# A change to a kernel

A Trainium2 kernel in raw Bass. Each change is traced through the code before it is run; then its result is given, and at the end why.

## The inputs

From the reference program:

~~~python
D_MODEL = 1024
BATCH = 1
SEQ = 512
DEPTH = 2
DEC_BATCH = 8
DEC_SEQ = 8
PAST_LEN = 4096
PAGE_SIZE = 128
N_EVEN = (DEPTH + 1) // 2
N_ODD = DEPTH // 2
HALF = D_MODEL // 2
MLSTM_HEADS = 4
MLSTM_HD = HALF // MLSTM_HEADS
RWKV_HD = 64
RWKV_HEADS = HALF // RWKV_HD
RWKV_W_LORA = 64
RWKV_A_LORA = 64
RWKV_G_LORA = 128
GLA_HEADS = 4
GLA_DK = HALF // 2 // GLA_HEADS
GLA_DV = HALF // GLA_HEADS
GLA_QK = GLA_HEADS * GLA_DK
GLA_GATE_RANK = 16
GLA_TAU = 16.0
S5_CH = HALF
S5_GROUP = 16
S5_GROUPS = S5_CH // S5_GROUP
S5_P = 64
D_FF = ((8 * D_MODEL // 3 + 255) // 256) * 256
CONV_W = 3
CHUNK = 64
EPS = 1e-6
RWKV_LN_EPS = 64e-5
M_INIT = -1e30
MLSTM_COLS = 4 * HALF + 2 * MLSTM_HEADS
RWKV_COLS = 3 * HALF + RWKV_W_LORA + RWKV_A_LORA + RWKV_G_LORA
EVEN_COLS = MLSTM_COLS + RWKV_COLS
GLA_COLS = 2 * GLA_QK + 2 * HALF + GLA_GATE_RANK
ODD_COLS = GLA_COLS + S5_CH
kernel_name = 'hybrid_mlstm_rwkv7_gla_s5_step'
~~~

The reference program's inputs, by name, type and shape:

~~~text
x_prompt: float32 [1, 512, 1024]
x_sample: float32 [8, 8, 1024]
state_mlstm_C: float32 [1, 8, 4, 128, 128]
state_mlstm_n: float32 [1, 8, 4, 128]
state_mlstm_m: float32 [1, 8, 4]
state_rwkv_S: float32 [1, 8, 8, 64, 64]
state_rwkv_shift: float32 [1, 8, 1792]
state_gla_S: float32 [1, 8, 4, 64, 128]
state_s5_re: float32 [1, 8, 32, 64]
state_s5_im: float32 [1, 8, 32, 64]
state_ffn_conv: float32 [2, 8, 2, 5632]
norm_mix: float32 [2, 1024]
norm_ffn: float32 [2, 1024]
norm_final: float32 [1024]
e_w_in: float32 [1, 1024, 3848]
e_b_if: float32 [1, 8]
e_mu: float32 [1, 1792]
e_w0: float32 [1, 512]
e_w_up: float32 [1, 64, 512]
e_a0: float32 [1, 512]
e_a_up: float32 [1, 64, 512]
e_g_up: float32 [1, 128, 512]
e_k_k: float32 [1, 512]
e_k_a: float32 [1, 512]
e_r_k: float32 [1, 512]
e_ln_m_g: float32 [1, 512]
e_ln_r_g: float32 [1, 512]
e_ln_r_b: float32 [1, 512]
e_w_out: float32 [1, 1024, 1024]
o_w_in: float32 [1, 1024, 2064]
o_a_up: float32 [1, 16, 256]
o_a_b: float32 [1, 256]
o_ln_g: float32 [1, 512]
o_lam_re: float32 [1, 32, 64]
o_lam_im: float32 [1, 32, 64]
o_log_step: float32 [1, 32]
o_b_re: float32 [1, 32, 64, 16]
o_b_im: float32 [1, 32, 64, 16]
o_c_re: float32 [1, 32, 16, 64]
o_c_im: float32 [1, 32, 16, 64]
o_d: float32 [1, 512]
o_w_glu: float32 [1, 512, 512]
o_w_out: float32 [1, 1024, 1024]
f_w_up: float32 [2, 1024, 5632]
f_conv_w: float32 [2, 3, 5632]
f_conv_b: float32 [2, 5632]
f_w_down: float32 [2, 2816, 1024]
~~~

## The kernel

This version passes the check below. Parts that the changes do not touch are left out, as marked.

~~~python
from contextlib import ExitStack
import numpy as np
import concourse.bass as bass
from concourse import mybir
from concourse.alu_op_type import AluOpType as ALU
F32 = mybir.dt.float32
ACT = mybir.ActivationFunctionType
AX = mybir.AxisListType
P = 128
D_MODEL, SEQ, DEC_BATCH, DEC_SEQ = 1024, 512, 8, 8
HALF = D_MODEL // 2
NSAMP = DEC_BATCH * DEC_SEQ
T = SEQ + NSAMP
TH = T // 2
KT = D_MODEL // P
D_FF = ((8 * D_MODEL // 3 + 255) // 256) * 256
FT = D_FF // P
NSEQ = 1 + DEC_BATCH
MH, MHD = 4, 128
RP, RHD = 4, 64
GH, GDK, GDV = 4, 64, 128
L = 128
LR = 64
NCH = SEQ // L
NCR = SEQ // LR
# ... lines 26 to 44 left out
CHUNK0 = {}
# ... lines 46 to 48 left out
    CHUNK0[_name] = _u
# ... lines 50 to 53 left out
AHEAD = FT - KT
USE = {}
# ... lines 56 to 58 left out
    USE[_name] = _u
# ... lines 60 to 91 left out
    s, tt = i[:, None], i[None]
# ... lines 93 to 114 left out
class Chain:
    def __init__(self, eng, sem):
        self.eng, self.sem, self.n, self.i, self.per = eng, sem, 0, None, 0
    def __call__(self, ins):
        ins.then_inc(self.sem, 1)
# ... lines 120 to 124 left out
    def loop(self, i, per, first=0):
        self.i, self.per, self.start = i, per, self.n
        self.n -= per * first
        self.first = first
    def end_loop(self, times):
        assert self.n + self.per * self.first - self.start == self.per, (self.n - self.start, self.per)
        self.n = self.start + self.per * times
        self.i = None
def program(nc, d, o):
    ctx = ExitStack()
    with ctx:
        def sb(name, *shape):
            return ctx.enter_context(nc.sbuf_tensor(name, list(shape), F32))
        def both(name, *shape):
            with nc.sbuf_tensor(name + "_r", list(shape), mybir.dt.float32r) as rounded:
                pass
            return sb(name, *shape), rounded
# ... lines 142 to 150 left out
        S = Sems()
        xT = sb("xT", P, KT, T)
        hT, hT_r = both("hT", P, KT, T)
        w_ring = sb("w_ring", P, 2, KT * P)
        dual, dual_r = both("dual", P, 5632)
# ... lines 156 to 162 stand in the diff
        R_EARLY, R_LATE = (0, FT * T), (15896, FT * T)
        with nc.sbuf_tensor("arena_r0", [P, R_EARLY[1]], mybir.dt.float32r) as arena_r0:
            with nc.sbuf_tensor("gap", [P, R_LATE[0] - R_EARLY[1]], F32):
                with nc.sbuf_tensor("arena_r1", [P, R_LATE[1]], mybir.dt.float32r) as arena_r1:
                    pass
        arena = sb("arena", P, NA)
# ... lines 169 to 173 left out
        def at(off, *shape, mem=None):
            n = int(np.prod(shape))
            assert off + n <= NA, (off, n)
            v = (arena if mem is None else mem)[:, off:off + n]
            if len(shape) == 1:
                return v
            names = [f"a{i}" for i in range(len(shape))]
            return v.rearrange(f"p ({' '.join(names)}) -> p {' '.join(names)}", **dict(zip(names[1:], shape[1:])))
# ... lines 182 to 195 left out
        def tt(eng, out, a, b, op):
            return eng.tensor_tensor(out, a, b, op)
        def stt(out, a, s, b, op0, op1):
            return nc.vector.scalar_tensor_tensor(out=out, in0=a, scalar=s, in1=b, op0=op0, op1=op1)
# ... lines 200 to 219 left out
        r_f, r_i, r_B, r_m, r_a, r_s, r_w, r_e = (rows[0:4, k, :] for k in range(8))
# ... lines 221 to 241 left out
        DUAL, ARENA = 0, 1
        def on(where, off, *shape):
            if where == DUAL:
                return at(off, *shape, mem=dual_r)
            r, base = (arena_r0, R_EARLY[0]) if off < R_LATE[0] else (arena_r1, R_LATE[0])
            assert off - base + int(np.prod(shape)) <= R_LATE[1]
            return at(off - base, *shape, mem=r)
        w_hi, w_lo = (on(DUAL, o, 2, KT * P) for o in (0, 2 * KT * P))
# ... lines 250 to 254 left out
        for name_, off in (("e_out", 4608), ("ffn0", 15896), ("o_in", 22848), ("o_out", 4608), ("ffn1", 15896)):
            H_HI[name_] = [on(ARENA, off + T * k, T) for k in range(KT)]
# ... lines 257 to 266 left out
        PF = at(X0 + 1536, 2, 4, 64)
# ... lines 268 to 270 left out
        Sr = at(W4 + 932, 4, 64)
        QT = at(W4 + 676, 4, 64)
        Gs = at(9216, 2, 4, 320)
# ... lines 274 to 280 stand in the diff
        act_hi = on(ARENA, 15896, FT, T)
        block = ctx.enter_context(nc.Block())
        WL = [S("w_landed0"), S("w_landed1")]
        FREE = [S("psum_free0"), S("psum_free1")]
        def all_free(eng, name, n):
            for s in range(2):
                eng.wait_ge(FREE[s], (USE[name] + n) // 2 + 1)
# ... lines 288 to 290 left out
        wad = at(10048, KT, GRANK)
# ... lines 292 to 332 left out
        UC, US = (at(17408 + 2048 * k, SG, NBP) for k in range(2))
# ... lines 334 to 341 left out
        def odd_sp(sp, stream, out):
            sp.wait_ge(S("proj_done"), USE["down0"] + 8)
# ... lines 344 to 353 left out
            sp.wait_ge(S("proj_done"), USE["o_in"] + O_TILES)
# ... lines 355 to 385 left out
            stream("o_out")
            sp.wait_ge(S("proj_done"), USE["ffn1"])
            sp.wait_ge(S("out_written"), 16 * 7)
# ... lines 389 to 396 stand in the diff
        FSPLIT = 11
        def input_matrices(E, chain, cs, tmp, done, k0, k1):
            n, tmp = cs.stop - cs.start, tmp[:, :, cs]
            for k in range(k0, k1):
                s = BL - 1 - k
                new, nsw = FZ[:, :, s, cs], fsw[:, k % 2, :, cs]
                if k == 0:
                    x, sw, r, i = BC4[:, 0, :, cs], BC4[:, 1, :, cs], wr, wis
                else:
                    x, sw, r, i = FZ[:, :, s + 1, cs], fsw[:, (k + 1) % 2, :, cs], lr, lis
# ... lines 407 to 436 left out
        def odd_pool(pool, chain):
            pool.wait_ge(S("s5_lam"), 1)
            pool.wait_ge(S("s5_bx_in"), 48)
            pool.wait_ge(S("proj_done"), USE["o_in"] + O_TILES)
# ... lines 441 to 446 left out
        def odd_pe(pe, norm, project, head_norm):
# ... lines 448 to 465 left out
            for c in range(NCH + 1):
                n, c0 = (L, L * c) if c < NCH else (NSAMP, SEQ)
# ... lines 468 to 571 left out
        def odd_act(act, A, chain, norm, evac, head_norm, split_h):
# ... lines 573 to 575 left out
            A(halves(adown), PP[2][0:GRANK, :, 0:TH], ACT.Copy).then_inc(S("ad_copied"), 1)
# ... lines 577 to 580 left out
            for t in range(2):
                chain(A(BC[:, t, :], BC[:, t, :], ACT.Exp, scale=-1.0))
                A(BC[:, t, :], BC[:, t, :], ACT.Ln, bias=1.0).then_inc(S("gl_sp"), 1)
# ... lines 584 to 610 left out
            for c in range(NCH + 1):
                n, c0 = (L, L * c) if c < NCH else (NSAMP, SEQ)
                act.wait_ge(S("gl_tok"), c + 1)
                A(vt[0:n].rearrange("p a b -> p (a b)"), bank(4)[0:n, :], ACT.Copy)
                A(kgt[0:n].rearrange("p a b -> p (a b)"), bank(5)[0:n, 0:256], ACT.Copy).then_inc(S("gl_tokc"), 1)
# ... lines 616 to 625 left out
            for b in range(8):
                act.wait_ge(S("s5_ft"), b + 1)
                A(FZT[:, 4 * b:4 * b + 4, :].rearrange("p a b -> p (a b)"), bank(b % 2), ACT.Copy).then_inc(
                    S("s5_ftc"), 1)
            for b in range(8):
                act.wait_ge(S("s5_k"), b + 1)
                A(Kb[:, 4 * b:4 * b + 4, :].rearrange("p a b -> p (a b)"), bank(2 + b % 2)[0:SC, :],
                  ACT.Copy).then_inc(S("s5_kc"), 1)
            act.wait_ge(S("M_in"), 16 * BL)
            for b in range(8):
                act.wait_ge(S("s5_z"), b + 1)
                A(ZZ[:, 0, 4 * b:4 * b + 4, :].rearrange("p a b -> p (a b)"), bank(4 + b % 2)[:, 0:4 * NB],
                  ACT.Copy).then_inc(S("s5_zc"), 1)
            for e, (b, (g0, g1)) in enumerate(zip(Y_BANKS, Y_GROUPS)):
                act.wait_ge(S("s5_y"), e + 1)
                A(Yb[:, g0:g1, :].rearrange("p a b -> p (a b)"), bank(b)[:, 0:(g1 - g0) * NB],
                  ACT.Copy).then_inc(S("s5_yc"), 1)
# ... lines 643 to 649 left out
        def odd_dve(dve, V, chain, norm_split, residual, head_norm, split_h):
# ... lines 651 to 675 left out
            def diffs(k):
# ... lines 677 to 681 left out
                tt(V, high, bh, ref, ALU.subtract).then_inc(S("gl_d"), 1)
# ... lines 683 to 693 left out
            for out, shift in ((t_s, 0.0), (t_c, np.pi / 2)):
# ... lines 695 to 700 left out
                ins = V.tensor_scalar(out, out, -3.1415925, None, ALU.max)
                if shift:
                    ins.then_inc(S("s5_ab"), 1)
# ... lines 704 to 763 left out
            dve.wait_ge(S("proj_done"), USE["o_in"] + O_TILES)
# ... lines 765 to 812 left out
            cs = slice(0, FSPLIT)
# ... lines 814 to 821 left out
            while n < NBP:
                c0, s0, c1, s1 = UC[:, :, 0:n], US[:, :, 0:n], UC[:, :, n:2 * n], US[:, :, n:2 * n]
# ... lines 824 to 871 left out
        def _(sp):
            def stream(name):
                c0 = CHUNK0[name]
                if name in RUNS:
                    t0, n = RUNS[name]
                    with sp.Fori(0, (n - 2) // 2) as i:
                        for s in range(2):
                            sp.wait_ge(S("w_split"), 2 * i + (c0 + s + 1))
                            sp.dma_start(w_ring[:, s, :], d["w"][bass.ds(2 * i + (t0 + 2 + s), 1)].rearrange(
                                "a p n -> p (a n)")).then_inc(WL[s], 16)
                    done = c0 + n
                else:
                    l = int(name[4:])
                    def load(e, i):
                        tile, j = e // 3, e % 3
                        k0, nk = DCH[j]
                        if i is None:
                            sp.wait_ge(S("w_split"), c0 + e - 1)
                            src = d["w_down"][8 * l + tile, :, k0 * P:(k0 + nk) * P]
                        else:
                            sp.wait_ge(S("w_split"), 6 * i + (c0 + e - 1))
                            src = d["w_down"][bass.ds(2 * i + (8 * l + tile), 1), :, k0 * P:(k0 + nk) * P].rearrange(
                                "a p n -> p (a n)")
                        sp.dma_start(w_ring[:, e % 2, 0:nk * P], src).then_inc(WL[e % 2], 16)
# ... lines 896 to 904 left out
                for s in range(2):
                    sp.wait_ge(S("w_split"), done + s - 1)
                    if nxt in RUNS:
                        sp.dma_start(w_ring[:, s, :], d["w"][RUNS[nxt][0] + s]).then_inc(WL[s], 16)
                    else:
                        k0, nk = DCH[s]
                        sp.dma_start(w_ring[:, s, 0:nk * P], d["w_down"][8 * int(nxt[4:]), :, k0 * P:(k0 + nk) * P]
                                     ).then_inc(WL[s], 16)
            nout = [0]
            def out(name, src):
                nout[0] += 16
                sp.dma_start(o[name], src).then_inc(S("out_written"), 16)
# ... lines 917 to 922 left out
            for s in range(2):
                sp.dma_start(w_ring[:, s, :], d["w"][s]).then_inc(WL[s], 16)
# ... lines 925 to 928 left out
            sp.dma_start(convp[:], d["convp"]).then_inc(S("e_small_in"), 16)
            stream("e_in")
            sp.wait_ge(S("proj_done"), E_TILES)
            sp.dma_start(Csf, d["C"]).then_inc(S("C_in"), 16)
            for s in range(2):
                sp.wait_ge(S(f"ext_free{s}"), 1 + 7)
# ... lines 935 to 944 left out
            sp.wait_ge(S("rk_st"), NCR + 1)
# ... lines 946 to 948 left out
            stream("e_out")
            sp.wait_ge(S("sS_written"), 16)
            sp.wait_ge(S("proj_done"), USE["ffn0"])
# ... lines 952 to 959 stand in the diff
                sp.wait_ge(S(n), 16)
            sp.wait_ge(S("out_written"), nout[0])
        @block.gpsimd
        def _(pool):
            G = nc.gpsimd
            chain = Chain(pool, S("pool_chain"))
            def split(w, hi, lo, sem):
                one = (bc(ones[:, 0:w.shape[1]], 2, w.shape[2]) if len(w.shape) == 3
                       else ones[:, 0:1].to_broadcast(list(w.shape)))
                chain(tt(G, hi, w, one, ALU.mult))
                tt(G, lo, w, hi, ALU.subtract).then_inc(sem, 1)
            def chunk(s, n=KT * P):
                split(w_ring[:, s, 0:n], w_hi[:, s, 0:n], w_lo[:, s, 0:n], S("w_split"))
            def project(name, first=0):
                with pool.Fori(first, RUNS[name][1] // 2) as i:
                    chain.loop(i, 2, first)
                    for s in range(2):
                        pool.wait_ge(WL[s], 16 * i + 16 * (CHUNK0[name] // 2 + 1))
# ... lines 978 to 985 stand in the diff
                        tile, j = e // 3, e % 3
                        pool.wait_ge(WL[e % 2], 48 * i + 16 * (CHUNK0[f"down{l}"] // 2 + e // 2 + 1))
                        if j == 1:
                            pool.wait_ge(S("proj_done"), 2 * i + (USE[f"down{l}"] + tile))
                        else:
                            pool.wait_ge(S("chunk_used"), 4 * i + (16 * l + 2 * tile + (j == 2) + 1))
                        chunk(e % 2, DCH[j][1] * P)
                    chain.end_loop(4)
# ... lines 994 to 997 left out
            for s in range(2):
                pool.wait_ge(WL[s], 16)
                chunk(s)
            project("e_in", 1)
            for p in range(RP):
                a, cum, em = (prep[:, k, p % 2, :] for k in (1, 2, 4))
                pool.wait_ge(S("rw_exp"), p + 1)
                pool.wait_ge(S("rw_k"), p + 1)
                tt(G, BK[:, p, 0, :], BK[:, p, 0, :], em, ALU.mult)
                tt(G, BK[:, p, 1, :], a, em, ALU.mult)
# ... lines 1008 to 1014 stand in the diff
            split(wad, wad_hi, wad_lo, S("small_split"))
            project("o_in")
# ... lines 1017 to 1023 stand in the diff
            def norm(n):
                for k in range(KT):
                    pe.wait_ge(S("sq_ready"), 8 * n + k + 1)
                    for a in range(2):
                        last = mm(PP[3][:, a, 0:TH], ones, sq[:, k % 2, a * TH:(a + 1) * TH], k == 0, k == KT - 1)
                    last.then_inc(S("sq_used"), 1)
            def project(name):
                n = RUNS[name][1]
                for s in range(2):
                    pe.wait_ge(S("w_split"), CHUNK0[name] + s + 1)
                    pe.wait_ge(FREE[s], USE[name] // 2 + 1)
                    for k in range(KT):
                        if s == 0:
                            pe.wait_ge(S("h_lo"), 8 * SPLIT[name] + k + 1)
                        c = slice(k * P, (k + 1) * P)
                        for a in range(2):
                            h = slice(a * TH, (a + 1) * TH)
                            last = mm3(PP[s][:, a, 0:TH], w_hi[:, s, c], w_lo[:, s, c],
                                       H_HI[name][k][:, h], hT_r[:, k, h], k == 0, k == KT - 1)
                    last.then_inc(S("proj_done"), 1)
                with pe.Fori(1, n // 2) as i:
                    for s in range(2):
                        pe.wait_ge(S("w_split"), 2 * i + (CHUNK0[name] + s + 1))
                        pe.wait_ge(FREE[s], i + (USE[name] // 2 + 1))
                        for a in range(2):
                            h = slice(a * TH, (a + 1) * TH)
                            for k in range(KT):
                                c = slice(k * P, (k + 1) * P)
                                last = mm3(PP[s][:, a, 0:TH], w_hi[:, s, c], w_lo[:, s, c],
                                           H_HI[name][k][:, h], hT_r[:, k, h], k == 0, k == KT - 1)
                        last.then_inc(S("proj_done"), 1)
            def down(l):
                c0 = CHUNK0[f"down{l}"]
                with pe.Fori(0, 4) as i:
                    for s in range(2):
                        pe.wait_ge(FREE[s], i + (USE[f"down{l}"] // 2 + 1))
                        for j, (k0, nk) in enumerate(DCH):
                            c = (3 * s + j) % 2
                            pe.wait_ge(S("w_split"), 6 * i + (c0 + 3 * s + j + 1))
                            pe.wait_ge(S("act_lo"), FT * l + (AHEAD if k0 + nk <= AHEAD else FT if k0 + nk == FT
                                                              else k0 + nk))
                            for a in range(2):
                                h = slice(a * TH, (a + 1) * TH)
                                for k in range(k0, k0 + nk):
                                    b = slice((k - k0) * P, (k - k0 + 1) * P)
                                    last = mm3(PP[s][:, a, 0:TH], w_hi[:, c, b], w_lo[:, c, b],
                                               act_hi[:, (k + KT) % FT, h], act_lo[:, k, h], k == 0,
                                               k == FT - 1)
                            last.then_inc(S("proj_done" if j == 2 else "chunk_used"), 1)
            def head_norm(nm, src, sqs, avg, mean=True):
                if mean:
                    for h in range(4):
                        pe.wait_ge(S("hn_src"), HN[nm] + h + 1)
                        for a in range(2):
                            last = mm(PP[h][:, a, 0:TH], avg, src[:, h, a * TH:(a + 1) * TH])
                        last.then_inc(S("hn_mean"), 1)
                for h in range(4):
                    pe.wait_ge(S("hn_sq"), HN[nm] + h + 1)
                    for a in range(2):
                        last = mm(PP[h][:, a, 0:TH], avg, sqs[:, h, a * TH:(a + 1) * TH])
# ... lines 1084 to 1090 stand in the diff
                    if h >= 2:
                        pe.wait_ge(S("ml_qh"), h - 1)
                    for a in range(2):
                        last = mm(PP[h % 2][:, a, 0:TH], sel[:, h, :], r_s[:, a * TH:(a + 1) * TH])
                    last.then_inc(S("ml_bcast"), 1)
                for h in range(MH):
                    mm(bank(4)[:, 12 * h:12 * h + 12], sel[:, h, :], r_dec[:, 0:12])
# ... lines 1098 to 1104 stand in the diff
                    cols = slice(c0, c0 + n)
                    if c:
                        pe.wait_ge(S("ml_att"), c)
                    for h in range(MH):
                        mm(bank(0)[0:n, h * n:(h + 1) * n], zm[:, 4 + h, cols], zm[:, h, cols])
                    for h in range(MH):
# ... lines 1111 to 1115 left out
                    for h in range(MH):
                        nc.tensor.transpose(bank(2)[0:n, h * P:(h + 1) * P], zm[:, 8 + h, cols], ident)
                    for h in range(MH):
# ... lines 1119 to 1125 left out
                    for h in range(MH):
# ... lines 1127 to 1138 left out
                        last = mm(den, col4(h, P), qn[:, h, 0:n], False, h == MH - 1)
                    last.then_inc(S("ml_nd"), 1)
                    if c < NCH:
                        for h in range(MH):
# ... lines 1143 to 1153 left out
                            last.then_inc(S("ml_supd"), 1)
                pe.wait_ge(S("ml_den"), 1)
                pe.wait_ge(S("ml_sst"), 11)
# ... lines 1157 to 1163 stand in the diff
                    pe.wait_ge(S("rw_kksq"), p + 1)
                    for a in range(2):
                        last = mm(PP[0][64:72, a, 0:TH], col8(p), AR[:, p, 1, a * TH:(a + 1) * TH], p == 0,
# ... lines 1167 to 1242 left out
                def seq_r1(c):
                    g = c % 2
                    pe.wait_ge(S("rk_tokc"), 2 * c + 2)
                    pe.wait_ge(S("rk_st"), c + 1 if c < NCR else NCR + 1)
                    if c == NCR:
                        pe.wait_ge(S("rS_in"), 16)
                        pe.wait_ge(S("rk_uc"), c)
                        for p in range(RP):
                            for r in rows2():
                                for j in range(8):
# ... lines 1253 to 1259 stand in the diff
                    for p in range(RP):
                        for r in rows2():
                            out = bank(5)[r, 64 * p:64 * p + 64]
                            if c < NCR:
# ... lines 1264 to 1267 left out
                    last.then_inc(S("rk_r1"), 1)
                def seq_u(c):
                    pe.wait_ge(S("rk_r1c"), c + 1 if c < NCR else NCR + 2)
                    for q in range(2):
                        pe.wait_ge(S(f"rk_lc{q}"), 6 * c + (6 if c < NCR else 3))
# ... lines 1273 to 1328 left out
                pe.wait_ge(S("rk_yc"), NCR + 1)
# ... lines 1330 to 1361 left out
        def _(act):
            A = nc.scalar.activation
            chain = Chain(act, S("act_chain"))
            def norm(n):
                for k in range(KT):
                    if n == 0:
                        act.wait_ge(S(f"x_in{k // 4}"), 16 * (1 + k // 4))
                    else:
                        act.wait_ge(FREE[k % 2], USE[ADDS[n - 1]] // 2 + k // 2 + 2)
# ... lines 1371 to 1375 left out
                A(rstd[:, :], rstd[:, :], ACT.Exp, scale=-0.5).then_inc(S("rstd_ready"), 1)
            def split_h(name):
                q = SPLIT[name]
                for k in range(KT):
                    if name[1:] == "_out":
                        act.wait_ge(S("ycat"), (0 if name == "e_out" else 8) + k + 1)
                    else:
                        act.wait_ge(S("h_ready"), 8 * {"e_in": 0, "ffn0": 1, "o_in": 2, "ffn1": 3}[name] + k + 1)
                    A(H_HI[name][k], hT[:, k, :], ACT.Copy).then_inc(S("h_hi"), 1)
            def evac(name, j0, n, func, dst, scale=1.0):
                with act.Fori(0, n // 2) as i:
                    for s in range(2):
                        act.wait_ge(S("proj_done"), 2 * i + (USE[name] + j0 + s + 1))
                        out = dst[:, bass.ds(2 * i + s, 1), :].rearrange("p a n -> p (a n)")
                        A(halves(out), pair(s), func, scale=scale).then_inc(FREE[s], 1)
            def to_ext(s, lead):
                e = ext[:, s, :]
                A(e[:, lead:lead + TH], PP[s][:, 0, 0:TH], ACT.Copy)
                A(e[:, lead + TH:lead + SEQ], PP[s][:, 1, 0:SEQ - TH], ACT.Copy)
                samp = e[:, lead + SEQ:lead + SEQ + (8 + lead) * 8].rearrange("p (j n) -> p j n", j=8)
                return A(samp[:, :, lead:lead + 8],
                         PP[s][:, 1, SEQ - TH:TH].rearrange("p (j n) -> p j n", j=8), ACT.Copy)
            def head_norm(nm, src, sqs, n, eps, mean=True):
                for h in range(4):
                    act.wait_ge(S("hn_xc" if mean else "hn_src"), HN[nm] + h + 1)
                    A(sqs[:, h, :], src[:, h, :], ACT.Square).then_inc(S("hn_sq"), 1)
                for h in range(4):
                    act.wait_ge(S("hn_var"), HN[nm] + h + 1)
                    ins = A(halves(sqs[:, h, :]), pair(h), ACT.Ln, scale=1.0 / n, bias=eps)
                chain(ins)
# ... lines 1406 to 1429 stand in the diff
            act.wait_ge(S("gates_done"), 1)
            A(halves(r_i), PP[2][0:4, :, 0:TH], ACT.Identity, bias=v_("b_if", rows=4))
# ... lines 1432 to 1438 stand in the diff
            evac("e_in", 12, 4, ACT.Sigmoid, zm[:, 12:16, :])
            with act.Fori(0, 7) as i:
                for s in range(2):
                    act.wait_ge(S("proj_done"), 2 * i + (16 + s + 1))
                    act.wait_ge(S(f"ext_free{s}"), i + 1)
                    to_ext(s, 1).then_inc(FREE[s], 1)
            act.wait_ge(S("ml_rows"), 1)
            for r in (r_s, r_w, r_dec[:, 0:12]):
                A(r, r, ACT.Exp).then_inc(S("ml_exps"), 1)
            A(r_e, r_m, ACT.Exp, scale=-1.0).then_inc(S("ml_exps"), 1)
            for c in range(NCH + 1):
                n, c0 = (L, L * c) if c < NCH else (NSAMP, SEQ)
# ... lines 1451 to 1454 left out
                A(zm[:, 4:8, c0:c0 + n], bank(4)[:, 0:4 * n].rearrange("p (h n) -> p h n", h=4), ACT.Copy)
                A(r_s[:, c0:c0 + n], bank(5)[0:4, 0:n], ACT.Abs).then_inc(S("ml_outc"), 1)
# ... lines 1457 to 1466 left out
            for q, p in enumerate((1, 2, 3, 0)):
                act.wait_ge(S("rw_gate"), q + 1)
                A(halves(hT[:, 4 + p, :]), pair(p), ACT.Copy).then_inc(S("rw_gatec"), 1)
            for p in range(RP):
# ... lines 1471 to 1476 left out
                for q, b in ((0, "w0"), (1, "a0")):
                    A(halves(prep[:, q, p % 2, :]), pair(2 * (p % 2) + q), ACT.Sigmoid,
                      bias=v_(b, p)).then_inc(S("rw_sig"), 1)
                act.wait_ge(S("rw_cum"), p + 1)
                A(prep[:, 4, p % 2, :], prep[:, 2, p % 2, :], ACT.Exp, scale=-1.0)
                A(prep[:, 2, p % 2, :], prep[:, 2, p % 2, :], ACT.Exp)
# ... lines 1483 to 1491 stand in the diff
                A(U, bank(5)[:, 256:512].rearrange("p (a b) -> p a b", a=4), ACT.Copy).then_inc(S("rk_uc"), 1)
            def y_copy(c):
                act.wait_ge(S("rk_y"), c + 1)
                A(yr[:, :, LR * c:LR * c + LR], bank(6)[:, 0:256].rearrange("p (a b) -> p a b", a=4),
                  ACT.Copy).then_inc(S("rk_yc"), 1)
            act.wait_ge(S("rw_prep"), 4)
            act.wait_ge(S("rw_pool"), 4)
            for c in range(NCR + 1):
                if c >= 2:
                    act.wait_ge(S("rk_s"), c - 1)
                for q in range(2):
                    act.wait_ge(S("rk_tok"), 2 * c + q + 1)
                    A(tok[:, c % 2, 2 * q:2 * q + 2, :, :].rearrange("p a b c -> p (a b c)"), bank(4)[:, 0:384],
                      ACT.Copy).then_inc(S("rk_tokc"), 1)
# ... lines 1506 to 1524 left out
        def _(dve):
# ... lines 1526 to 1534 left out
            def low(name, k):
                dve.wait_ge(S("h_hi"), 8 * SPLIT[name] + k + 1)
                tt(V, hT_r[:, k, :], hT[:, k, :], H_HI[name][k], ALU.subtract).then_inc(S("h_lo"), 1)
# ... lines 1538 to 1544 left out
            def split_h(name):
                for k in range(KT):
                    low(name, k)
            def residual(name):
                with dve.Fori(0, 4) as i:
                    for s in range(2):
                        dve.wait_ge(S("proj_done"), 2 * i + (USE[name] + s + 1))
                        x = xT[:, bass.ds(2 * i + s, 1), :].rearrange("p a n -> p (a n)")
                        tt(V, halves(x), pair(s), halves(x), ALU.add).then_inc(FREE[s], 1)
            def head_norm(nm, src, sqs, n, mean=True):
                if mean:
                    for h in range(4):
                        dve.wait_ge(S("hn_mean"), HN[nm] + h + 1)
                        stt(halves(src[:, h, :]), pair(h), -1.0 / n, halves(src[:, h, :]), ALU.mult,
                            ALU.add).then_inc(S("hn_xc"), 1)
# ... lines 1560 to 1615 stand in the diff
                sf, si = r_a[:, 0:64], r_s[:, 0:64]
                chain(V.tensor_copy(sf, r_f[:, SEQ:T]))
                chain(V.tensor_copy(si, r_i[:, SEQ:T]))
# ... lines 1619 to 1624 left out
                chain(tt(V, r_i, r_i, r_B, ALU.subtract))
                chain(tt(V, r_a, r_B, r_m, ALU.subtract))
# ... lines 1627 to 1642 left out
            def token_shift():
                dve.wait_ge(S("e_small_in"), 80)
                chain(V.memset(ext[:, :, 0:1], 0.0))
                for s in range(2):
                    dve.sem_inc(S(f"ext_free{s}"), 1)
                tmp = sq
                with dve.Fori(0, 7) as i:
                    chain.loop(i, 4)
                    for s in range(2):
                        dve.wait_ge(FREE[s], i + (8 + 2))
                        e = ext[:, s, :]
                        samp = e[:, 1 + SEQ:1 + SEQ + 72].rearrange("p (j n) -> p j n", j=8)
                        k = 2 * i + s
                        sin = shin[:, bass.ds(k, 1), :].rearrange("p a n -> p (a n)")
                        so = shout[:, bass.ds(k, 1), :].rearrange("p a n -> p (a n)")
                        mu = vec[:, bass.ds(k + VEC["mu"], 1)]
                        z = zr[:, bass.ds(k, 1), :].rearrange("p a n -> p (a n)")
                        chain(V.tensor_copy(samp[:, :, 0], sin))
                        d1 = tmp[:, s, :]
                        tt(V, d1[:, 0:SEQ], e[:, 0:SEQ], e[:, 1:SEQ + 1], ALU.subtract)
                        chain(tt(V, d1[:, SEQ:T].rearrange("p (j n) -> p j n", j=8), samp[:, :, 0:8],
                                 samp[:, :, 1:9], ALU.subtract))
                        stt(z[:, 0:SEQ], d1[:, 0:SEQ], mu, e[:, 1:SEQ + 1], ALU.mult, ALU.add)
                        stt(z[:, SEQ:T].rearrange("p (j n) -> p j n", j=8),
                            d1[:, SEQ:T].rearrange("p (j n) -> p j n", j=8), mu, samp[:, :, 1:9], ALU.mult,
                            ALU.add).then_inc(S("shifted"), 1)
                        V.tensor_copy(so[:, 0:1], e[:, SEQ:SEQ + 1])
                        V.tensor_copy(so[:, 1:9], samp[:, :, 8]).then_inc(S(f"ext_free{s}"), 1)
                    chain.end_loop(7)
            def mlstm():
                for h in range(MH):
# ... lines 1674 to 1680 stand in the diff
                V.memset(vaug[:, :, 128:129], 1.0)
                chain(V.memset(Cst, 0.0))
                for c in range(NCH + 1):
                    n, c0 = (L, L * c) if c < NCH else (NSAMP, SEQ)
# ... lines 1685 to 1692 left out
                    q = qh[:, :, c0:c0 + n]
# ... lines 1694 to 1706 left out
                    if c < NCH:
                        tt(V, ktok, kp, bc(wlc[:, c, :], 2, 128), ALU.mult).then_inc(S("ml_tokc"), 1)
                        dve.wait_ge(S("ml_upd"), c + 1)
                        for h in range(MH):
                            last = stt(Cst[:, h, :], Cst[:, h, :], decb[:, h, c:c + 1],
# ... lines 1712 to 1714 left out
                    else:
                        vt.then_inc(S("ml_tokc"), 1)
                        chain(tt(V, wlm[0:64], bc(wlc[0:64, c, :], 2, 8), bc(seqmask[0:64, :], 1, 4), ALU.mult))
                        for h in range(MH):
# ... lines 1719 to 1724 left out
                        for g in range(11):
                            e0, e1 = 3 * g, min(3 * g + 3, 32)
                            dve.wait_ge(S("ml_supd"), g + 1)
# ... lines 1728 to 1734 stand in the diff
                head_norm("mn", zm[:, 4:8, :], zm[:, 8:12, :], MHD)
                dve.wait_ge(S("sC_written"), 16)
                for h in range(MH):
                    stt(hT[:, h, :], zm[:, 4 + h, :], v_("ln_m_g", h), zm[:, 12 + h, :], ALU.mult,
                        ALU.mult).then_inc(S("ycat"), 1)
            def rwkv_prep():
# ... lines 1741 to 1755 left out
                for p in range(RP):
# ... lines 1757 to 1760 left out
                    tt(V, ex, cum, ld, ALU.subtract).then_inc(S("rw_cum"), 1)
# ... lines 1762 to 1770 left out
                    stt(kk, kk, -1.0, ex, ALU.mult, ALU.mult).then_inc(S("rw_prep"), 1)
            def rwkv():
# ... lines 1773 to 1781 left out
                def level(c, k):
                    top = 5 if c < NCR else 2
                    for q in range(2):
# ... lines 1785 to 1790 left out
                        else:
                            dst = new[:, :, 1, :] if k < top else PF[:, c % 2, 2 * q:2 * q + 2, :]
# ... lines 1793 to 1811 left out
                dve.wait_ge(S("rk_uc"), NCR + 1)
# ... lines 1813 to 1827 left out
                dve.wait_ge(S("rk_yc"), NCR + 1)
# ... lines 1829 to 1833 left out
            for s in range(2):
                dve.sem_inc(FREE[s], 1)
# ... lines 1836 to 1861 left out
def host_arrays(x_prompt, x_sample, state_mlstm_C, state_mlstm_n, state_mlstm_m, state_rwkv_S, state_rwkv_shift,
# ... lines 1863 to 1896 left out
    cs = np.stack([_pairs(state_ffn_conv[k].reshape(16, -1)) for k in range(2)])
# ... lines 1898 to 1920 left out
def _tokens(y):
    y = y.transpose(1, 0, 2).reshape(D_MODEL, T).T
    return y[:SEQ].reshape(1, SEQ, D_MODEL), y[SEQ:].reshape(DEC_BATCH, DEC_SEQ, D_MODEL)
# ... lines 1924 to 1934 left out
def _conv(c):
    return c.reshape(P, FT, 2, NSEQ, 2).transpose(3, 4, 2, 1, 0).reshape(NSEQ, 2, 2 * D_FF)
def kernel(**inputs):
# ... lines 1938 to 1944 stand in the diff
    r = run(nc, [{f"in_{k}": v for k, v in ins.items()}], core_ids=[0]).results[0]
    r = {k: r[f"out_{k}"] for k in OUT}
    p, s = _even_states(r)
# ... lines 1948 to 1954 left out
~~~

## The check

Each version is built for the chip and then run in the instruction-level simulator with its race detector on. The run must end, and the outputs must be finite and agree with the reference within bounds. A version can fail by a data race, a semaphore race, a deadlock, NaN or inf, wrong values, a read of memory that it has not written, or a refusal by the build. The simulator fills memory that was never written with NaN and refuses most reads of bytes that still belong to an earlier tile.

## Change 1, to the kernel above

~~~diff
--- before.py
+++ after.py
@@ -156,7 +156,9 @@
         cst = sb("cst", P, NCONST)
         vec = sb("vec", P, NVEC)
         convp = sb("convp", P, 2, CONVC)
-        ext = sb("ext", P, 2, 2 + SEQ + 10 * DEC_BATCH)
+        ext = sb("ext", P, 2, 2 + SEQ + 10 * DEC_BATCH + 8)
+        NCV = 2 + SEQ + 10 * DEC_BATCH
+        cv = sb("cv", P, 2, 2, NCV)
         rstd = sb("rstd", P, T)
         sq = sb("sq", P, 2, T)
         NA = 28632
@@ -274,7 +276,6 @@
         SS = at(9216 + 2560, 4, 8, 64)
         UVm = dring[:, 0:4096].rearrange("p (a q j n) -> p a q j n", a=2, q=4, j=8)
         actv = at(0, FT, T)
-        cv = at(12672, 3, T)
         convin = at(14400, 2 * FT, 16)
         convout = at(15104, 2 * FT, 18)
         act_lo = on(ARENA, 0, FT, T)
@@ -389,8 +390,7 @@
             sp.dma_start(convin, d["conv_state"][1]).then_inc(S("convin_in"), 16)
             stream("ffn1")
             stream("down1")
-            for s in range(2):
-                sp.wait_ge(S(f"ext_free{s}"), 1 + 7 + 2 * FT)
+            sp.wait_ge(S("conv_out"), 4 * FT)
             out("conv1", convout)
             sp.wait_ge(S("h_ready"), 40)
             out("y", hT[:])
@@ -952,8 +952,7 @@
             sp.dma_start(convin, d["conv_state"][0]).then_inc(S("convin_in"), 16)
             stream("ffn0")
             stream("down0")
-            for s in range(2):
-                sp.wait_ge(S(f"ext_free{s}"), 1 + 7 + FT)
+            sp.wait_ge(S("conv_out"), 2 * FT)
             out("conv0", convout)
             odd_sp(sp, stream, out)
             for n in ("sC_written", "sS_written", "sG_written"):
@@ -978,8 +977,37 @@
                         pool.wait_ge(S("proj_done"), 2 * i + (USE[name] + s - 1))
                         chunk(s)
                     chain.end_loop(RUNS[name][1] // 2 - first)
+            def ffn(l):
+                name = f"ffn{l}"
+                for s in range(2):
+                    pool.wait_ge(WL[s], 16 * (CHUNK0[name] // 2 + 1))
+                    pool.wait_ge(S("proj_done"), USE[name] + s - 1)
+                    chunk(s)
+                for s in range(2):
+                    pool.wait_ge(S(f"ext_free{s}"), 1 + 7 + FT * l)
+                G.memset(ext[:, :, 0:2], 0.0)
+                pool.wait_ge(S("convin_in"), 16 * (l + 1))
+                def state_in(t):
+                    i, s = t // 2, t % 2
+                    pool.wait_ge(S(f"ext_free{s}"), 1 + 7 + FT * l + i)
+                    samp = ext[:, s, 2 + SEQ:NCV].rearrange("p (j n) -> p j n", j=8)
+                    G.tensor_copy(samp[:, :, 0:2], convin[:, t, :].rearrange("p (j n) -> p j n", j=8)).then_inc(
+                        S("conv_in"), 1)
+                def state_out(t):
+                    i, s = t // 2, t % 2
+                    pool.wait_ge(FREE[s], i + (USE[name] // 2 + 2))
+                    last2 = ext[:, s, SEQ:NCV + 8].rearrange("p (j n) -> p j n", j=9)[:, :, 0:2]
+                    G.tensor_copy(convout[:, t, :].rearrange("p (j n) -> p j n", j=9), last2).then_inc(
+                        S("conv_out"), 1)
+                state_in(0)
+                state_in(1)
+                for t in range(2 * FT):
+                    state_out(t)
+                    if t + 2 < 2 * FT:
+                        state_in(t + 2)
             def down(l):
                 pool.wait_ge(S("proj_done"), USE[f"down{l}"] - 1)
+                pool.wait_ge(S("w_split"), CHUNK0[f"down{l}"])
                 with pool.Fori(0, 4) as i:
                     chain.loop(i, 6)
                     for e in range(6):
@@ -1008,7 +1036,7 @@
                 tt(G, AR[:, p, 1, :], zr[:, p, :], cum, ALU.mult).then_inc(S("rw_pool"), 1)
             pool.wait_ge(S("rs_st"), 1)
             project("e_out")
-            project("ffn0")
+            ffn(0)
             down(0)
             pool.wait_ge(S("chunk_used"), 17)
             pool.wait_ge(S("o_small_in"), 32)
@@ -1017,7 +1045,7 @@
             odd_pool(pool, chain)
             pool.wait_ge(S("s5_y"), len(Y_BANKS))
             project("o_out")
-            project("ffn1")
+            ffn(1)
             down(1)
         @block.tensor
         def _(pe):
@@ -1084,7 +1112,7 @@
                     last.then_inc(S("hn_var"), 1)
             def mlstm():
                 pe.wait_ge(S("consts_in"), 16)
-                pe.wait_ge(S("ml_exps"), 4)
+                pe.wait_ge(S("ml_exps"), 5)
                 pe.wait_ge(FREE[0], USE["e_out"] // 2 + 1)
                 pe.wait_ge(FREE[1], USE["e_out"] // 2 + 1)
                 for h in range(MH):
@@ -1098,7 +1126,7 @@
                 for c in range(NCH + 1):
                     n = L if c < NCH else NSAMP
                     last = mm(bank(4)[0:n, 48 + 4 * c:52 + 4 * c], r_w[:, L * c:L * c + n], ident[0:4, 0:4])
-                last.then_inc(S("ml_small"), 1)
+                last.then_inc(S("ml_bcast"), 1)
                 pe.wait_ge(S("ml_qh"), 4)
                 for c in range(NCH + 1):
                     n, c0 = (L, L * c) if c < NCH else (NSAMP, SEQ)
@@ -1157,7 +1185,7 @@
                 for h in range(MH):
                     for a in range(2):
                         last = mm(PP[h][:, a, 0:TH], sel[:, h, :], r_s[:, a * TH:(a + 1) * TH])
-                    last.then_inc(S("ml_emt"), 1)
+                    last.then_inc(S("ml_bcast"), 1)
                 head_norm("mn", zm[:, 4:8, :], zm[:, 8:12, :], ones)
             def rwkv():
                 for p in range(RP):
@@ -1253,7 +1281,7 @@
                                     e = SEQ + 8 * j
                                     last = mm(bank(5)[r, 64 * p + 8 * j:64 * p + 8 * j + 8], SS[r, p, j, :],
                                               AR[r, p, 0, e:e + 8])
-                        last.then_inc(S("rs_qt"), 1)
+                        last.then_inc(S("rk_r1"), 1)
                         pe.wait_ge(S("rk_r1c"), NCR + 1)
                     elif c:
                         pe.wait_ge(S("rk_uc"), c)
@@ -1406,24 +1434,44 @@
                 for h in range(4):
                     A(sqs[:, h, :], sqs[:, h, :], ACT.Exp, scale=-0.5).then_inc(S("hn_std"), 1)
             def ffn(l):
-                base = USE[f"ffn{l}"]
-                for first, end in ((0, AHEAD), (AHEAD, FT)):
-                    with act.Fori(first, end) as i:
-                        for s in range(2):
-                            act.wait_ge(S("proj_done"), 2 * i + (base + s + 1))
-                            act.wait_ge(S(f"ext_free{s}"), i + (1 + 7 + FT * l))
-                            to_ext(s, 2).then_inc(FREE[s], 1)
-                        act.wait_ge(S("gate_conv"), i + (1 + FT * l))
-                        A(cv[:, 2, :], cv[:, 1, :], ACT.Silu).then_inc(S("silu_done"), 1)
-                        if end == AHEAD:
-                            act.wait_ge(S("act_ready"), i + (1 + FT * l))
-                            src, dst = (v[:, bass.ds(i + o, 1), :].rearrange("p a n -> p (a n)")
-                                        for v, o in ((actv, 0), (act_hi, KT)))
-                            A(dst, src, ACT.Copy).then_inc(S("act_hi"), 1)
+                name = f"ffn{l}"
+                base, c0 = USE[name], CHUNK0[name]
+                def weight_hi(t):
+                    act.wait_ge(WL[t % 2], 16 * ((c0 + t) // 2 + 1))
+                    act.wait_ge(S("proj_done"), base + t - 1)
+                    A(w_hi[:, t % 2, :], w_ring[:, t % 2, :], ACT.Copy).then_inc(S("w_hi"), 1)
+                def silu(i):
+                    act.wait_ge(S("ext_free1"), 1 + 7 + FT * l + i + 1)
+                    g = cv[:, i % 2, 1, :]
+                    A(g, g, ACT.Silu).then_inc(S("silu_done"), 1)
+                def hi(i):
+                    act.wait_ge(S("act_ready"), i + (1 + FT * l))
+                    A(act_hi[:, (i + KT) % FT, :], actv[:, i, :], ACT.Copy).then_inc(S("act_hi"), 1)
+                for i in range(FT):
+                    for s in range(2):
+                        t = 2 * i + s
+                        if t + 2 < 2 * FT:
+                            weight_hi(t + 2)
+                        act.wait_ge(S("proj_done"), base + t + 1)
+                        act.wait_ge(S(f"ext_free{s}"), 1 + 7 + FT * l + i)
+                        if 2 * FT * l + t >= 2:
+                            act.wait_ge(S("conv_out"), 2 * FT * l + t - 1)
+                        to_ext(s, 2).then_inc(FREE[s], 1)
+                        act.wait_ge(FREE[s], base // 2 + i + 2)
+                        act.wait_ge(S("conv_in"), 2 * FT * l + t + 1)
+                        if FT * l + i >= 2:
+                            act.wait_ge(S("act_ready"), FT * l + i - 1)
+                        p0 = 8 * i + 4 * s
+                        A(cv[:, i % 2, s, 0:NCV - 2], ext[:, s, 0:NCV - 2], ACT.Identity, bias=convp[:, l, p0 + 3:p0 + 4],
+                          scale=convp[:, l, p0:p0 + 1]).then_inc(S("tap0"), 1)
+                        if s == 0 and i:
+                            silu(i - 1)
+                        if s == 1 and 0 < i <= AHEAD:
+                            hi(i - 1)
+                silu(FT - 1)
                 act.wait_ge(S("proj_done"), base + 2 * FT)
                 for k in range(AHEAD, FT):
-                    act.wait_ge(S("act_ready"), k + 1 + FT * l)
-                    A(act_hi[:, k - AHEAD, :], actv[:, k, :], ACT.Copy).then_inc(S("act_hi"), 1)
+                    hi(k)
             norm(0)
             split_h("e_in")
             act.wait_ge(S("x_in1"), 32)
@@ -1432,7 +1480,7 @@
             chain(A(halves(r_f), PP[2][32:36, :, 0:TH], ACT.Identity, bias=v_("b_if", rows=4, r0=32)))
             chain(A(r_B, r_f, ACT.Abs))
             chain(A(r_B, r_B, ACT.Exp, scale=-1.0))
-            A(r_B, r_B, ACT.Ln, bias=1.0).then_inc(S("ml_softplus"), 1)
+            A(r_B, r_B, ACT.Ln, bias=1.0).then_inc(S("ml_exps"), 1)
             evac("e_in", 0, 4, ACT.Copy, zm[:, 0:4, :])
             evac("e_in", 4, 4, ACT.Copy, zm[:, 4:8, :], MHD ** -0.5)
             evac("e_in", 8, 4, ACT.Copy, zm[:, 8:12, :])
@@ -1483,9 +1531,9 @@
                 A(prep[:, 3, p % 2, :], prep[:, 3, p % 2, :], ACT.Exp).then_inc(S("rw_exp"), 1)
             def r1_copy(c):
                 if c == NCR:
-                    act.wait_ge(S("rs_qt"), 1)
+                    act.wait_ge(S("rk_r1"), NCR + 1)
                     A(QT, bank(5)[:, 0:256].rearrange("p (a b) -> p a b", a=4), ACT.Copy).then_inc(S("rk_r1c"), 1)
-                act.wait_ge(S("rk_r1"), c + 1)
+                act.wait_ge(S("rk_r1"), c + 1 if c < NCR else NCR + 2)
                 A(R1, bank(5)[:, 0:256].rearrange("p (a b) -> p a b", a=4), ACT.Copy).then_inc(S("rk_r1c"), 1)
             def u_copy(c):
                 act.wait_ge(S("rk_u"), c + 1)
@@ -1560,56 +1608,47 @@
                 for h in range(4):
                     dve.wait_ge(S("hn_std"), HN[nm] + h + 1)
                     chain(tt(V, src[:, h, :], src[:, h, :], sqs[:, h, :], ALU.mult))
-            def conv_pair(l, i):
-                base = USE[f"ffn{l}"] // 2
-                for s in range(2):
-                    dve.wait_ge(FREE[s], i + (base + 2))
-                    e = ext[:, s, :]
-                    samp = e[:, 2 + SEQ:2 + SEQ + 80].rearrange("p (j n) -> p j n", j=8)
-                    par = convp[:, l, :].rearrange("p (t s k) -> p t s k", s=2, k=4)[
-                        :, bass.ds(i, 1), s, :].rearrange("p a k -> p (a k)")
-                    cin = convin.rearrange("p (t s) k -> p t s k", s=2)[:, bass.ds(i, 1), s, :].rearrange(
-                        "p a k -> p (a k)").rearrange("p (j n) -> p j n", j=8)
-                    cout = convout.rearrange("p (t s) k -> p t s k", s=2)[:, bass.ds(i, 1), s, :].rearrange(
-                        "p a k -> p (a k)")
-                    chain(V.tensor_copy(samp[:, :, 0:2], cin))
-                    c = cv[:, s, :]
-                    cs = c[:, SEQ:T].rearrange("p (j n) -> p j n", j=8)
-                    V.tensor_scalar(c[:, 0:SEQ], e[:, 0:SEQ], par[:, 0:1], par[:, 3:4], ALU.mult, ALU.add)
-                    chain(V.tensor_scalar(cs, samp[:, :, 0:8], par[:, 0:1], par[:, 3:4], ALU.mult, ALU.add))
-                    for k in (1, 2):
-                        stt(c[:, 0:SEQ], e[:, k:k + SEQ], par[:, k:k + 1], c[:, 0:SEQ], ALU.mult, ALU.add)
-                        ins = stt(cs, samp[:, :, k:k + 8], par[:, k:k + 1], cs, ALU.mult, ALU.add)
-                        if k == 1 or s == 0:
-                            chain(ins)
-                        else:
-                            ins.then_inc(S("gate_conv"), 1)
-                    V.tensor_copy(cout[:, 0:2], e[:, SEQ:SEQ + 2])
-                    V.tensor_copy(cout[:, 2:18].rearrange("p (j n) -> p j n", j=8),
-                                  samp[:, :, 8:10]).then_inc(S(f"ext_free{s}"), 1)
-                dve.wait_ge(S("silu_done"), i + (1 + FT * l))
-                out = actv[:, bass.ds(i, 1), :].rearrange("p a n -> p (a n)")
-                tt(V, out, cv[:, 0, :], cv[:, 2, :], ALU.mult).then_inc(S("act_ready"), 1)
             def ffn(l):
-                chain(V.memset(ext[:, :, 0:2], 0.0))
-                dve.wait_ge(S("convin_in"), 16 * (l + 1))
-                for first, end in ((0, AHEAD), (AHEAD, FT)):
-                    with dve.Fori(first, end) as i:
-                        chain.loop(i, 7, first)
-                        conv_pair(l, i)
-                        if end == AHEAD:
-                            dve.wait_ge(S("act_hi"), i + (1 + FT * l))
-                            lo, x, hi = (v[:, bass.ds(i + o, 1), :].rearrange("p a n -> p (a n)")
-                                         for v, o in ((act_lo, 0), (actv, 0), (act_hi, KT)))
-                            tt(V, lo, x, hi, ALU.subtract).then_inc(S("act_lo"), 1)
-                        chain.end_loop(end - first)
+                name = f"ffn{l}"
+                def weight_lo(t):
+                    dve.wait_ge(S("w_hi"), (2 * FT - 2) * l + t - 1)
+                    b = t % 2
+                    tt(V, w_lo[:, b, :], w_ring[:, b, :], w_hi[:, b, :], ALU.subtract).then_inc(S("w_split"), 1)
+                def gated(i):
+                    dve.wait_ge(S("silu_done"), i + (1 + FT * l))
+                    dve.wait_ge(S("ext_free0"), 1 + 7 + FT * l + i + 1)
+                    x, g = cv[:, i % 2, 0, :], cv[:, i % 2, 1, :]
+                    tt(V, actv[:, i, 0:SEQ], x[:, 0:SEQ], g[:, 0:SEQ], ALU.mult)
+                    xs, gs = (v[:, 2 + SEQ:NCV].rearrange("p (j n) -> p j n", j=8)[:, :, 0:8] for v in (x, g))
+                    tt(V, actv[:, i, SEQ:T].rearrange("p (j n) -> p j n", j=8), xs, gs, ALU.mult).then_inc(
+                        S("act_ready"), 1)
+                def lo(i):
+                    dve.wait_ge(S("act_hi"), i + (1 + FT * l))
+                    tt(V, act_lo[:, i, :], actv[:, i, :], act_hi[:, (i + KT) % FT, :],
+                       ALU.subtract).then_inc(S("act_lo"), 1)
+                n = NCV - 2
+                dve.wait_ge(S("w_split"), CHUNK0[name] + 2)
+                for i in range(FT):
+                    for s in range(2):
+                        t = 2 * i + s
+                        if t + 2 < 2 * FT:
+                            weight_lo(t + 2)
+                        e, c, p0 = ext[:, s, :], cv[:, i % 2, s, 0:n], 8 * i + 4 * s
+                        dve.wait_ge(S("tap0"), 2 * FT * l + t + 1)
+                        stt(c, e[:, 1:1 + n], convp[:, l, p0 + 1:p0 + 2], c, ALU.mult, ALU.add).then_inc(S("tap1"), 1)
+                        if s == 0 and i:
+                            gated(i - 1)
+                        if s == 1 and 0 < i <= AHEAD:
+                            lo(i - 1)
+                        dve.wait_ge(S("tap1"), 2 * FT * l + t + 1)
+                        stt(c, e[:, 2:2 + n], convp[:, l, p0 + 2:p0 + 3], c, ALU.mult, ALU.add).then_inc(
+                            S(f"ext_free{s}"), 1)
+                gated(FT - 1)
                 for k in range(AHEAD, FT):
-                    dve.wait_ge(S("act_hi"), k + 1 + FT * l)
-                    tt(V, act_lo[:, k, :], actv[:, k, :], act_hi[:, k - AHEAD, :],
-                       ALU.subtract).then_inc(S("act_lo"), 1)
+                    lo(k)
             def mlstm_rows():
                 dve.wait_ge(S("consts_in"), 16)
-                dve.wait_ge(S("ml_softplus"), 1)
+                dve.wait_ge(S("ml_exps"), 1)
                 chain(stt(r_f, r_f, 0.0, r_B, ALU.min, ALU.subtract))
                 chain(V.tensor_tensor_scan(r_B, c_("scan128", T, 4), r_f, 0.0, ALU.mult, ALU.add))
                 dve.wait_ge(S("e_small_in"), 80)
@@ -1674,7 +1713,7 @@
                     dve.wait_ge(S("ml_bcast"), h + 1)
                     tt(V, halves(qh[:, h, :]), halves(zm[:, h, :]), pair(h % 2), ALU.mult).then_inc(S("ml_qh"), 1)
                 dve.wait_ge(S("ml_qh"), 4)
-                dve.wait_ge(S("ml_small"), 1)
+                dve.wait_ge(S("ml_bcast"), MH + 1)
                 V.tensor_copy(decb.rearrange("p a b -> p (a b)"), bank(4)[:, 0:48])
                 V.tensor_copy(wlc[:, 0:NCH, :].rearrange("p a b -> p (a b)"), bank(4)[:, 48:48 + 4 * NCH])
                 V.tensor_copy(wlc[0:64, NCH, :], bank(4)[0:64, 48 + 4 * NCH:52 + 4 * NCH])
@@ -1728,7 +1767,7 @@
                             tt(V, Csf[:, e0:e1, :], Csf[:, e0:e1, :], bank(6 + g % 2)[:, 0:129 * (e1 - e0)].rearrange(
                                 "p (a b) -> p a b", b=129), ALU.add).then_inc(S("ml_sst"), 1)
                 for h in range(MH):
-                    dve.wait_ge(S("ml_emt"), h + 1)
+                    dve.wait_ge(S("ml_bcast"), MH + h + 2)
                     tt(V, halves(zm[:, 4 + h, :]), halves(zm[:, 4 + h, :]), pair(h),
                        ALU.mult).then_inc(S("hn_src"), 1)
                 dve.wait_ge(S("hn_src"), 4)
@@ -1938,7 +1977,7 @@
     import concourse.bacc as bacc
     from concourse.bass_utils import run_bass_kernel_spmd as run
     ins = host_arrays(**{k: np.asarray(v) for k, v in inputs.items()})
-    nc = bacc.Bacc("TRN2", target_bir_lowering=False, num_devices=1)
+    nc = bacc.Bacc("TRN2", target_bir_lowering=False, num_devices=1, dynamic_dma_scratch_size=1024)
     d = {k: nc.dram_tensor(f"in_{k}", v.shape, F32, kind="ExternalInput").ap() for k, v in ins.items()}
     o = {k: nc.dram_tensor(f"out_{k}", v, F32, kind="ExternalOutput").ap() for k, v in OUT.items()}
     program(nc, d, o)
~~~

### Trace

1. The hunks in order:
   - `ext` grows by 8 columns. A new buffer `cv` is P,2,2,`NCV`, where `NCV` = 2+512+80 = 594. The arena `cv` goes.
   - SP waits on `conv_out` at 2*FT and 4*FT before `conv0`/`conv1` leave.
   - Pool gets `ffn`: chunks 0 and 1, the memset of `ext[:, :, 0:2]`, `state_in`, `state_out`. `down` gains a `w_split` wait.
   - PE: `ml_exps` 5; `ml_small` and `ml_emt` fold into `ml_bcast`; `rs_qt` folds into `rk_r1`.
   - ACT: new `ffn` with `weight_hi`, tap 0, `silu`, `hi`; `ml_softplus` becomes `ml_exps`; new `rk_r1` counts.
   - DVE: new `ffn` with `weight_lo`, taps 1 and 2, `gated`, `lo`; matching waits for the merged semaphores.
   - The builder gets `dynamic_dma_scratch_size=1024`.

2. Merged semaphores. `ml_exps`: softplus gives 1, the loop over `r_s, r_w, r_dec` gives 4, `r_e` gives 5. DVE waits 1 and PE waits 5. `ml_bcast`: four heads give 4, the small matmuls 5 = `MH + 1`, the last four 6..9; DVE waits `MH + h + 2` = 6..9. `rk_r1`: c = 0..NCR-1 give NCR, the QT matmuls NCR+1, the last R1 NCR+2; ACT waits NCR+1 and then NCR+2. PE holds the last one behind `rk_r1c` NCR+1. All three agree.

3. Space. `cv` takes 2*2*594*4 = 9504 bytes per partition and `ext` 64 more, while the scratch argument falls to 1024. The values of `NVEC` and `NCONST` are left out, so no total can be formed. Pool issues no DMA in the printed lines, so nothing printed needs the larger scratch.

4. Weight pipeline, FT = 22, 44 tiles. Do two engines incrementing `w_split` confuse a wait? Pool brings it to c0+2; DVE starts behind `dve.wait_ge(S("w_split"), CHUNK0[name] + 2)`; t = 2..43 bring c0+44. Pool resumes behind `pool.wait_ge(S("w_split"), CHUNK0[f"down{l}"])`. The two incrementers are therefore ordered. ACT `weight_hi(2)` waits `proj_done` base+1, so tile 0 has been consumed; at t = 43 it waits base+42, so tile 41 is done. DVE waits `w_hi` at (42)l+t-1: 1 for t = 2, 42 for t = 43, and 43 for the first of l = 1. SP reloads a ring slot only after `w_split`, which follows both reads. This closes.

5. `ext` slots. `to_ext(s, 2)` writes columns 2..513 and samp columns 2..9 of each ten. `state_in` writes samp columns 0 and 1. For t = 2 `state_in` waits `ext_free0` ≥ 9, given by tap 2 of tile 0, which itself follows taps 0 and 1. `to_ext` for t = 2 waits `ext_free0` 9 and `conv_out` 1, so `state_out(0)` has read. For l = 1, t = 0 it waits 43 of 44, exactly tile 42 of the same slot. Closed at both ends.

6. Does `state_out` run out of bounds or read unwritten bytes? The view is 512..601, nine rows of ten, inside width 602. The selected pairs are 512,513; 522,523; ...; 592,593. The last pair is samp j = 7, columns 8 and 9 (514+70+8 = 592), which `to_ext` wrote. Columns 594..601 are not selected.

7. Deadlock trial. ACT t = 0: `weight_hi(2)` needs tile 0 from PE, which Pool's chunk 0 feeds; then `to_ext` and tap 0, with `conv_in` 1 from Pool. DVE then runs `weight_lo(2)` and taps 1 and 2. ACT t = 2: `conv_in` 3 needs `state_out(0)` and `ext_free0` 9, both already reachable. `silu(0)` needs `ext_free1` 9, from DVE t = 1. DVE t = 2 runs `gated(0)`, needing that silu; ACT t = 3 `hi(0)` needs `act_ready` 1. At i = 2 tap 0 needs `act_ready` 1, already given. At the end `silu(21)` precedes `gated(21)`, then `hi(14..21)` and `lo(14..21)`. No cycle appears.

8. Activation slots. `act_hi[:, (i + KT) % FT]` gives 8..21 for i = 0..13 and 0..7 for 14..21. The latter overlap the ffn `H_HI`, but only after `proj_done` reaches base+44. PE uses `(k + KT) % FT`. This agrees.

9. Operands. ACT takes `scale` and `bias` as [P,1] SBUF columns 8i+4s and 8i+4s+3, as the Trainium skill's ScalarE page allows; the old `(t s k)` layout gives the same indices. Pool touches only SBUF. Taps 1 and 2 are `scalar_tensor_tensor` in SBUF with a wait on `tap1` between them.

10. Who writes every byte of `cv`? Tap 0 writes `cv[:, i % 2, s, 0:NCV - 2]`, columns 0..591. Taps 1 and 2 use `n = NCV - 2`, also 0..591. Their `ext` reads reach 2+592 = 594, all written. No printed tap writes `cv` columns 592 and 593.

11. Who reads them? `gated` reads 0..511, and `v[:, 2 + SEQ:NCV]` with `[:, :, 0:8]`: j = 7 starts at 584 and ends at 591. It avoids the tail, and the gap columns such as 512, 513, 522 were written by the taps. The silu is different: `g = cv[:, i % 2, 1, :]` spans all 594 columns, and `A(g, g, ACT.Silu)` reads and rewrites columns 592 and 593.

12. Could earlier data have been put there? `cv = sb("cv", P, 2, 2, NCV)` is a new allocation of its own, outside the arena and with no `_r` twin. The omitted lines are unchanged by the diff; nothing printed fills it. On the first call, `silu(0)`, slot 0, s = 1, the two tail columns hold the simulator's NaN fill. The Trainium skill's ScalarE page sends NaN to a per-function special result. `gated` never carries these columns onward, so the outputs would not show it; the read itself is the fault.

13. Weighing. The counts, slot reuse and issue order close. One fault remains, certain on every schedule: the first `A(g, g, ACT.Silu)` in ffn 0 reads two columns of `cv` per partition that no instruction wrote. It shows as a read of unwritten memory, with NaN on the way as the neighbouring label. The forecast is a failure at that instruction.

Verdict before the run: it reads memory that it has not written, or goes out of bounds (chance of passing: 14 in 100).

### Result

The version read memory that it had not written, or went out of bounds.

~~~text
RuntimeError: Attempt to read data for sbuf tensor cv (id: 16) accessed memory that's partially uninitialized
~~~

## Trying a fix

Step 11 found this fault. The message names `cv` and calls the accessed memory partially uninitialized; it gives no columns. By step 11 the part is columns 592 and 593, inside the 594-column `g` of `silu`. The repair gives `g` the taps' own span, `0:NCV - 2`, which needs no filler write.

~~~diff
--- before.py
+++ after.py
@@ -1443,5 +1443,5 @@
                 def silu(i):
                     act.wait_ge(S("ext_free1"), 1 + 7 + FT * l + i + 1)
-                    g = cv[:, i % 2, 1, :]
+                    g = cv[:, i % 2, 1, 0:NCV - 2]
                     A(g, g, ACT.Silu).then_inc(S("silu_done"), 1)
                 def hi(i):
~~~

The Silu now covers columns 0..591, all written by tap 0 and both later taps, while `gated` needs nothing beyond 591. No count, wait or allocation moves. The other reads of `cv` are already bounded. The first stop came early in ffn 0, so a race or a wrong value later in the new pipeline could still show; the traced counts close, which favours a pass. Chance of passing: 80 in 100.

The patched version passed the check.

The patched version passed, which bears out the cause; it was not run on a chip. The patch cures the fault: the Silu no longer takes in the two tail columns of `cv`, whose values nothing printed uses. It moves no wait and gives up no overlap and no part of the change. The message names no instruction, so "early in ffn 0" rests on the printed order. No other printed reader of `cv` needs mending.

## Why change 1 failed

The rule that decides the case comes from the check: a version can fail by a read of memory that it has not written, even where no output depends on the bytes.

In the kernel before the change, each `cv` row had `T` = 576 columns. The taps filled `c[:, 0:SEQ]` and `c[:, SEQ:T]`, so the full-row Silu read only written bytes.

On a chip (not run) the outputs would likely be unharmed, since Silu acts per element and `gated` selects no tail column.

The trace in hindsight. The forecast of a failure was right. Steps 10 and 11 decided it, by setting the taps' written span against the columns that Silu takes, and they hold. Step 3 could form no space total, and step 12 relied on left-out lines not filling `cv`; the message settles step 12. The patched version passed with only the Silu operand narrowed, so in the check the doubts on space, counts, slot reuse and deadlock close too; it was not run on a chip.

To carry over. When a change gives a scratch buffer padded rows and writes only part of each row, compare the column span of every reader with the span written, especially an in-place activation that still takes the whole row with `:`.
